# A change to a kernel

A Trainium2 kernel in Tile for eight cores. Each change is traced through the code before it is run; then its result is given, and at the end why.

## The inputs

From the reference program:

~~~python
D_MODEL = 1024
BATCH = 1
SEQ = 2048
DEPTH = 1
HEAD_DIM = 64
D_ATTN = D_MODEL // 2
D_RWKV = D_MODEL - D_ATTN
N_Q_HEADS = D_ATTN // HEAD_DIM
N_KV_HEADS = max(1, N_Q_HEADS // 4)
Q_PER_KV = N_Q_HEADS // N_KV_HEADS
D_KV = N_KV_HEADS * HEAD_DIM
WINDOW = 128
BLOCK = 128
N_BUCKETS = 32
MAX_DISTANCE = 128
N_RWKV_HEADS = D_RWKV // HEAD_DIM
LORA_DECAY = 64
LORA_ICLR = 64
LORA_GATE = 128
RWKV_COLS = 3 * D_RWKV + LORA_DECAY + LORA_ICLR + LORA_GATE
RWKV_SPLITS = (D_RWKV, 2 * D_RWKV, 3 * D_RWKV, 3 * D_RWKV + LORA_DECAY, 3 * D_RWKV + LORA_DECAY + LORA_ICLR)
D_IN = D_ATTN + 2 * D_KV + RWKV_COLS
D_FF = 4 * D_MODEL
CONV_WIDTH = 3
NORM_EPS = 1e-6
GN_EPS = 64e-5
NEG_INF = -1e30
kernel_name = "hymba_swa_sink_rwkv7_convffn_sandwich"
_drawn_inputs = setup_float32
def setup_float32(seed: int = 0) -> dict:
    key = jax.random.key(0)
    ks = jax.random.split(key, 24)
    L = DEPTH
    nrm = lambda k, shape, s: jax.random.normal(k, shape, jnp.float32) * s
    return {
        "x": jax.random.normal(ks[0], (BATCH, SEQ, D_MODEL), jnp.float32),
        "norm_mix_pre": 1.0 + nrm(ks[1], (L, D_MODEL), 0.02),
        "norm_mix_post": 1.0 + nrm(ks[2], (L, D_MODEL), 0.02),
        "norm_ffn_pre": 1.0 + nrm(ks[3], (L, D_MODEL), 0.02),
        "norm_ffn_post": 1.0 + nrm(ks[4], (L, D_MODEL), 0.02),
        "w_in": nrm(ks[5], (L, D_MODEL, D_IN), D_MODEL ** -0.5),
        "rel_bias": nrm(ks[6], (N_BUCKETS, N_Q_HEADS), 0.5),
        "sinks": nrm(ks[7], (L, N_Q_HEADS), 0.5),
        "rwkv_shift_mix": jax.random.uniform(ks[8], (L, RWKV_COLS), jnp.float32),
        "w0": jax.random.uniform(ks[9], (L, D_RWKV), jnp.float32, -5.0, 0.0),
        "w_decay_up": nrm(ks[10], (L, LORA_DECAY, D_RWKV), 0.5 * LORA_DECAY ** -0.5),
        "a0": nrm(ks[11], (L, D_RWKV), 0.1),
        "w_iclr_up": nrm(ks[12], (L, LORA_ICLR, D_RWKV), 0.5 * LORA_ICLR ** -0.5),
        "w_gate_up": nrm(ks[13], (L, LORA_GATE, D_RWKV), LORA_GATE ** -0.5),
        "k_k": 0.85 + nrm(ks[14], (L, D_RWKV), 0.05),
        "k_a": 1.0 + nrm(ks[15], (L, D_RWKV), 0.05),
        "r_k": nrm(ks[16], (L, N_RWKV_HEADS, HEAD_DIM), 0.1),
        "ln_x_g": 1.0 + nrm(ks[17], (L, D_RWKV), 0.02),
        "ln_x_b": nrm(ks[18], (L, D_RWKV), 0.02),
        "w_out": nrm(ks[19], (L, D_MODEL, D_MODEL), D_MODEL ** -0.5),
        "w_ffn_up": nrm(ks[20], (L, D_MODEL, 2 * D_FF), D_MODEL ** -0.5),
        "conv_w": nrm(ks[21], (L, CONV_WIDTH, 2 * D_FF), CONV_WIDTH ** -0.5),
        "conv_b": nrm(ks[22], (L, 2 * D_FF), 0.02),
        "w_ffn_down": nrm(ks[23], (L, D_FF, D_MODEL), D_FF ** -0.5),
    }
def setup_float32(seed=0):
    import zlib
    import numpy as np
    out = dict(_drawn_inputs(seed))
    spreads = {}
    factors = {'norm_mix_post': 3.38,
     'norm_ffn_pre': 3.603,
     'norm_ffn_post': 17.528,
     'sinks': 43.048,
     'ln_x_g': 3.685,
     'ln_x_b': 3.771,
     'conv_b': 3.479}
    for name, (base, spread) in spreads.items():
        noise = np.random.default_rng([zlib.crc32(name.encode()), seed]).standard_normal(out[name].shape)
        drawn = base * np.exp(spread * noise) if base else spread * noise
        out[name] = __import__('jax').numpy.asarray(drawn.astype(out[name].dtype))
    for name, factor in factors.items():
        out[name] = (out[name] * factor).astype(out[name].dtype)
    return out
def setup_inputs():
    return {k: jnp.asarray(v).astype(jnp.bfloat16) for k, v in setup_float32(0).items()}
~~~

## The kernel

This version passes the check below. Parts that the changes do not touch are left out, as marked.

~~~python
import numpy as np
import concourse.bass as bass
import concourse.tile as tile
from concourse import mybir
BF = mybir.dt.bfloat16
F32 = mybir.dt.float32
AF = mybir.ActivationFunctionType
ALU = mybir.AluOpType
AX = mybir.AxisListType
GROUP = [list(range(8))]
KAPPA = float(np.exp(-0.5))
NEG = -1e30
def input_shard_spec():
    return {}
def _constants():
    ident = np.eye(128, dtype=np.float32)
    bones = np.kron(np.eye(2), np.ones((64, 64))).astype(np.float32)
    center = ident - bones / 64.0
    i = np.arange(64)
    strict_u = np.tile((i[:, None] < i[None, :]).astype(np.float32), (2, 1))
    incl_u = np.tile((i[:, None] <= i[None, :]).astype(np.float32), (2, 1))
    strict_l = np.tile((i[:, None] > i[None, :]).astype(np.float32), (2, 1))
    eye2 = np.tile(np.eye(64, dtype=np.float32), (2, 1))
    return np.concatenate([ident, bones, bones / 64.0, center, strict_u, incl_u, -strict_l, eye2, -strict_u, -incl_u, -ident], axis=1)
# ... lines 25 to 38 left out
def kernel(tc, ins, outs):
# ... lines 40 to 50 left out
    scratch = nc.dram_tensor("bias_scratch", (128 * 3072 + 3072,), BF)
    pid = nc.partition_id()
    W = lambda n: ins[n][0]
    x_all = ins["x"][0]
    from contextlib import ExitStack
    with ExitStack() as top:
        P = top.enter_context
        per = P(tc.tile_pool(name="per", bufs=1))
        ring = P(tc.tile_pool(name="ring", bufs=2))
        psum = P(tc.tile_pool(name="psum", bufs=5, space=bass.MemoryType.PSUM))
        uid = [0]
        def T(pool, shape, dt, name):
            return pool.tile(shape, dt, name=name, tag=name)
# ... lines 64 to 66 left out
        def table(name):
            pl = nc.scalar.preload_act_table_set(name)
            for a in acts:
                tc.add_manual_dep(pl.ins, a.ins.name, order, reason="table set")
            acts.clear()
            loaded[0] = pl
        def act_fn(o_, i_, func, **kw):
            a = nc.scalar.activation(o_, i_, func, **kw)
            tc.add_manual_dep(a.ins, loaded[0].ins.name, order, reason="table set")
            acts.append(a)
        def PS(shape, dt=F32):
            uid[0] += 1
            return psum.tile(shape, dt, name="ps%d" % uid[0], tag="ps")
        def PA(shape, dt=F32):
            uid[0] += 1
            return psum.tile(shape, dt, name="pa%d" % uid[0], tag="pa", bufs=3)
# ... lines 83 to 96 left out
        epsn = T(per, [128, 4], F32, "epsn")
        hT2 = T(per, [128, 8, 258], BF, "hT2")
        mixctx = ExitStack()
        mx = mixctx.enter_context(tc.tile_pool(name="mx", bufs=1))
        mx2 = mixctx.enter_context(tc.tile_pool(name="mx2", bufs=2))
        s1ctx = ExitStack()
        s1 = s1ctx.enter_context(tc.tile_pool(name="s1", bufs=1))
        x_halo = s1.tile([128, 1024], BF, name="x_halo", tag="tC")
# ... lines 105 to 113 left out
        for n, k in (("rwkv_shift_mix", 14), ("w0", 4), ("a0", 4), ("k_k", 4), ("k_a", 4), ("r_k", 4), ("ln_x_g", 4), ("ln_x_b", 4), ("norm_mix_pre", 8), ("norm_ffn_pre", 8)):
            rows[n] = (r0, k)
            r0 += k
        def load_row(eng, n):
            r0, k = rows[n]
            src = ins[n][0]
            if n == "r_k":
                src = src.rearrange("(a b) d -> a (b d)", b=2)
            else:
                src = src.rearrange("(n p) -> n p", p=128)
            eng.dma_start(prow[r0:r0 + k, :], src)
# ... lines 125 to 130 left out
        w_rv = ring.tile([128, 8, 512], BF, name="w_rv", tag="wu")
        w_att = T(mx, [128, 8, 768], BF, "w_att")
        w_in_src = W("w_in").rearrange("(k p) n -> p k n", p=128)
        def load_w(c0, c1):
            d0 = c0 if c0 < 1024 else c0 - 512
            nc.sync.dma_start(w_rw[:, :, d0:d0 + c1 - c0], w_in_src[:, :, 768 + c0:768 + c1])
# ... lines 137 to 144 left out
        for c0 in (512, 768, 0, 256):
# ... lines 146 to 175 left out
        def rsqrt_mean(pool, ss, scale, name, n=1):
            lg = pool.tile([128, n], F32, name=name + "l", tag="rsl", bufs=4)
            rs = pool.tile([128, n], F32, name=name + "r", tag="rsr", bufs=4)
            act_fn(lg[:], ss, AF.Ln, bias=epsn[:, 0:1], scale=scale)
            act_fn(rs[:], lg[:], AF.Exp, scale=-0.5)
            return rs
        MIX, W0, A0, KK, KA, RK, LG, LB, NM, NF = 0, 14, 18, 22, 26, 30, 34, 38, 42, 50
        hT = T(mx, [128, 8, 384], BF, "hT")
        def norm_t(src, dst, gain0, flag=None, after=None):
            junk = mx2.tile([128, 1024], BF, name="h", tag="h")
            ss = mx2.tile([128, 1], F32, name="ss", tag="ss")
            sq_ = nc.scalar.activation(junk[:], src, AF.Square, accum_out=ss[:])
            if after is not None:
                tc.add_manual_dep(sq_.ins, after.ins.name, order, reason="both row scales first")
            rs = rsqrt_mean(mx2, ss[:], 1.0 / 1024, "n")
            dg = mx2.tile([128, 128], BF, name="dg", tag="dg")
# ... lines 192 to 206 left out
            for q, tp in enumerate(tps):
                for k in range(4):
                    c = gain0 + q * 4 + k
                    nc.scalar.activation(dst[:, q * 4 + k, 0:127], tp[:, k, 0:127], AF.Identity, scale=par[:, c:c + 1])
        pp = PA([128, 64], BF)
        nc.tensor.transpose(pp[:, 0:58], prow[:], ident[0:58, 0:58])
        nc.vector.tensor_copy(par[:, 0:58], pp[:, 0:58])
        pcf = T(mx, [128, 2], F32, "pcf")
        nc.vector.tensor_copy(pcf[:], pc[:])
        norm_t(x_own[:, 0], hT[:, :, 128:256], NM)
        norm_t(x_own[:, 1], hT[:, :, 256:384], NM)
        norm_t(x_halo[:], hT[:, :, 0:128], NM, pcf[:, 0:1])
        omm = T(mx, [128, 14], F32, "omm")
        nc.vector.tensor_scalar(omm[:], par[:, MIX:MIX + 14], -1.0, 1.0, ALU.mult, ALU.add)
        oka = T(s1, [128, 4], F32, "oka")
        nc.vector.tensor_scalar(oka[:], par[:, KA:KA + 4], -1.0, 1.0, ALU.mult, ALU.add)
        brk = T(mx, [128, 4, 128], BF, "brk")
        for p in range(4):
            nc.vector.tensor_scalar(brk[:, p], sl["bones"], par[:, RK + p:RK + p + 1], None, ALU.mult)
        table("sigmoid_and_others")
        def shifted(m, dst):
            ps = (PS if m >= 12 or 4 <= m < 8 else PA)([128, 257])
            w, c = (w_rv, m - 8) if 8 <= m < 12 else (w_rw, m if m < 8 else m - 4)
            for k in range(8):
                m_ = nc.tensor.matmul(ps[:], w[:, k, c * 128:(c + 1) * 128], hT[:, k, 127:384], start=(k == 0), stop=(k == 7))
            tmp = mx2.tile([128, 256], F32, name="shtmp", tag="shtmp")
            nc.scalar.activation(tmp[:], ps[:, 1:257], AF.Identity, scale=omm[:, m:m + 1])
            nc.vector.scalar_tensor_tensor(dst, ps[:, 0:256], par[:, MIX + m:MIX + m + 1], tmp[:], ALU.mult, ALU.add)
            return m_
        f2 = lambda t: t.rearrange("p a b -> p (a b)")
        v16 = lambda t: t[:].rearrange("p a (c b) -> p (a c) b", b=64)
        H = lambda hp: slice(hp * 64, hp * 64 + 64)
        L1 = T(s1, [128, 256], BF, "L1")
        L2 = T(mx, [128, 256], BF, "L2")
        kT = T(s1, [128, 4, 256], BF, "kT")
        rT = T(s1, [128, 4, 256], BF, "rT")
        vT = T(mx, [128, 4, 256], BF, "vT")
        byhand = ExitStack()
# ... lines 245 to 248 left out
        cs = T(s1, [128, 1024], F32, "cs")
        kkr = T(s1, [128, 4, 256], BF, "kkr")
        sqk = s1.tile([128, 4, 256], BF, name="sqk", tag="tB")
        rn = s1.tile([128, 4, 256], BF, name="rn", tag="tC")
        kp = T(s1, [128, 4, 256], BF, "kp")
        PP = T(s1, [128, 16, 65], BF, "PP")
        Pi = T(s1, [128, 16, 64], BF, "Pi")
        PT = T(mx, [128, 16], F32, "PT")
        nc.gpsimd.memset(PP[:, :, 0:1], 1.0)
        def keys(p):
            shifted(4 + p, kT[:, p])
            nc.vector.tensor_scalar(kkr[:, p], kT[:, p], par[:, KK + p:KK + p + 1], None, ALU.mult)
        def low_rank(p):
            ps = PS([128, 2, 256])
            nc.tensor.matmul(ps[:, 0], wdp[:, p * 128:(p + 1) * 128], L1[:], start=True, stop=True)
            nc.tensor.matmul(ps[:, 1], wap[:, p * 128:(p + 1) * 128], L1[:], start=True, stop=True)
            act_fn(thw[:, p], ps[:, 0], AF.Sigmoid, bias=par[:, W0 + p:W0 + p + 1])
            act_fn(tha[:, p], ps[:, 1], AF.Sigmoid, bias=par[:, A0 + p:A0 + p + 1])
        def decay(p):
            nc.vector.tensor_tensor_scan(cs[:, p * 256:(p + 1) * 256], f2(seg16[:])[:, 0:256], thw[:, p], 0.0, ALU.mult, ALU.add)
        shifted(12, L1[:])
        act_fn(L1[0:64], L1[0:64], AF.Tanh)
        shifted(13, L2[:])
        keys(0)
        low_rank(0)
        low_rank(1)
        keys(1)
        decay(0)
        low_rank(2)
        decay(1)
        nc.gpsimd.tensor_tensor(sqk[:, 0:2], kkr[:, 0:2], kkr[:, 0:2], ALU.mult)
        keys(2)
        low_rank(3)
        decay(2)
        keys(3)
        decay(3)
        nc.gpsimd.tensor_tensor(sqk[:, 2:4], kkr[:, 2:4], kkr[:, 2:4], ALU.mult)
        act_fn(L2[:], L2[:], AF.Sigmoid)
        table("natural_log_exp_and_others")
        csv = cs[:].rearrange("p (a b) -> p a b", b=64)
        act_fn(Pi[:], csv, AF.Exp, scale=KAPPA)
        shifted(0, rT[:, 0])
        shifted(1, rT[:, 1])
        def key_norm(q):
            ps = PS([128, 512])
            nc.tensor.matmul(ps[:], sl["bones"], f2(sqk[:, 2 * q:2 * q + 2]), start=True, stop=True)
            lgt = T(s1, [128, 512], F32, "lgt%d" % q)
            nc.vector.tensor_scalar(lgt[:], ps[:], 1e-24, None, ALU.max)
            act_fn(lgt[:], lgt[:], AF.Ln, scale=float(2.0 ** 20))
            act_fn(f2(rn[:, 2 * q:2 * q + 2]), lgt[:], AF.Exp, scale=-0.5, bias=epsn[:, 2:3])
        key_norm(0)
        key_norm(1)
        Bt = T(mx, [128, 16, 64], BF, "Bt")
        Kt = T(mx, [128, 16, 64], BF, "Kt")
        AR = T(mx, [128, 4, 2, 2, 128], BF, "AR")
        ar6 = AR[:].rearrange("q p a m (d b) -> q (p a) m d b", d=2)
        e5 = lambda t: t[:].rearrange("q p (a d b) -> q (p a) d b", d=2, b=64)
        p5 = lambda lo: PP[:, :, lo:lo + 64].rearrange("q (x d) b -> q x d b", d=2)
        kk = T(s1, [128, 4, 256], BF, "kk")
        aPi = T(s1, [128, 4, 256], BF, "aPi")
        nc.vector.tensor_tensor(v16(aPi), v16(tha), Pi[:], ALU.mult)
        for p in range(4):
            nc.vector.tensor_scalar(kp[:, p], tha[:, p], par[:, KA + p:KA + p + 1], oka[:, p:p + 1], ALU.mult, ALU.add)
        act_fn(PP[:, :, 1:65], csv, AF.Exp, scale=-KAPPA)
        shifted(2, rT[:, 2])
        shifted(3, rT[:, 3])
        act_fn(PT[:], csv[:, :, 63], AF.Exp, scale=-KAPPA)
        nc.vector.tensor_tensor(kk[:], kkr[:], rn[:], ALU.mult)
        nc.vector.tensor_tensor(Bt[:], v16(kk), v16(aPi), ALU.mult)
        nc.vector.tensor_tensor(ar6[:, :, 0], e5(kk), p5(0), ALU.mult)
        nc.vector.tensor_tensor(ar6[:, :, 1], e5(rT), p5(1), ALU.mult)
        nc.vector.tensor_tensor(kp[:], kp[:], kT[:], ALU.mult)
        nc.vector.tensor_tensor(Kt[:], v16(kp), Pi[:], ALU.mult)
        rk = T(mx, [128, 4, 256], BF, "rk")
        nc.gpsimd.tensor_tensor(rk[:], rT[:], kp[:], ALU.mult)
        wkd = T(mx, [128, 8, 2, 2, 64], BF, "wkd")
        for k in range(8):
            nc.gpsimd.tensor_copy(wkd[:, k], w_att[:, k, 512:640].rearrange("p (g d) -> p g d", g=2).unsqueeze(2).broadcast_to([128, 2, 2, 64]))
        pcn = T(mx, [128, 128], BF, "pcn")
        nc.gpsimd.tensor_copy(pcn[:], pc[:, 1:2].broadcast_to([128, 128]))
        brow = T(mx, [8, 384], BF, "brow")
        bias1 = T(mx, [128, 8, 256], BF, "bias1")
        def bias_rows():
            ps = PA([8, 384])
            nc.tensor.matmul(ps[:], rb[:], oh[:], start=True, stop=True)
            nc.vector.tensor_tensor(brow[:], ps[:], ohn[:], ALU.add)
            nc.gpsimd.dma_start(bass.AP(scratch, 0, [[384, 8], [3072, 128], [1, 384]]), brow[:].unsqueeze(1).broadcast_to([8, 128, 384]))
            nc.gpsimd.dma_start(bias1[:], bass.AP(scratch, 127, [[3071, 128], [384, 8], [1, 256]]))
        def conv_params():
            cp_ = PA([128, 256], BF)
            for j in range(2):
                nc.tensor.transpose(cp_[:, j * 128:(j + 1) * 128], crow[:, j, :], ident)
            nc.vector.tensor_copy(cpar[:], cp_[:])
        XA = [T(mx, [128, 2, 4, 128], BF, "XA%d" % c) for c in range(2)]
# ... lines 343 to 349 left out
        def weave_proj():
            for j in range(4):
                ps = PA([128, 256])
                for k in range(8):
                    nc.tensor.matmul(ps[:], w_att[:, k, j * 128:(j + 1) * 128], hT[:, k, 128:384], start=(k == 0), stop=(k == 7))
                nc.scalar.activation(qz[0:64, j, 0, :], ps[0:64, :], AF.Identity, scale=0.125)
                nc.scalar.activation(qz[64:128, j, 1, :], ps[64:128, :], AF.Identity, scale=0.125)
                yield
            for g in range(2):
                ps = PA([128, 384])
                for k in range(8):
                    nc.tensor.matmul(ps[:], wkd[:, k, g].rearrange("p a d -> p (a d)"), hT[:, k, :], start=(k == 0), stop=(k == 7))
                nc.scalar.copy(akT[:, g], ps[:])
                yield
            for t in range(3):
                ps = PA([128, 128])
                for k in range(8):
                    nc.tensor.matmul(ps[:], hT[:, k, t * 128:(t + 1) * 128], w_att[:, k, 640:768], start=(k == 0), stop=(k == 7))
                nc.scalar.copy(avt[:, t].rearrange("p (g a d) -> p g a d", g=2, a=2), ps[:].rearrange("p (g d) -> p g d", g=2).unsqueeze(2).broadcast_to([128, 2, 2, 64]))
                yield
        soft = {}
        def weave_scores():
            for b in (1, 0):
                mm = T(s2, [128, 8], F32, "mm%d" % b)
                nm = T(s2, [128, 8], F32, "nm%d" % b)
                sm = T(s2, [128, 8], F32, "sm%d" % b)
                Pm = T(s2, [128, 8, 256], BF, "Pm%d" % b)
                for j in range(4):
                    ps = PA([128, 2, 256])
                    for g in range(2):
                        nc.tensor.matmul(ps[:, g], qz[:, j, g, b * 128:(b + 1) * 128], akT[:, j // 2, b * 128:b * 128 + 256], start=True, stop=False)
                        nc.tensor.matmul(ps[:, g], ident, bias1[:, j * 2 + g, :], start=False, stop=(b == 1))
                        if b == 0:
                            nc.tensor.matmul(ps[:, g, 0:128], ident, pcn[:], start=False, stop=True)
                    yield
                    h2_ = slice(j * 2, j * 2 + 2)
                    nc.vector.tensor_reduce(mm[:, h2_], ps[:], AX.X, ALU.max)
                    nc.vector.tensor_tensor(mm[:, h2_], mm[:, h2_], sinks[:, h2_], ALU.max)
                    nc.vector.tensor_scalar(nm[:, h2_], mm[:, h2_], -1.0, None, ALU.mult)
                    for g in range(2):
                        i = j * 2 + g
                        act_fn(Pm[:, i], ps[:, g], AF.Exp, bias=nm[:, i:i + 1], accum_out=sm[:, i:i + 1])
                sk = T(s2, [128, 8], F32, "sk%d" % b)
                nc.vector.tensor_tensor(sk[:], nm[:], sinks[:], ALU.add)
                act_fn(sk[:], sk[:], AF.Exp)
                nc.vector.tensor_tensor(sm[:], sm[:], sk[:], ALU.add)
                nc.vector.reciprocal(sm[:], sm[:])
                soft[b] = (Pm, sm)
        def normalise(b, eng):
            Pm, sm = soft[b]
            if eng is nc.gpsimd:
                eng.tensor_tensor(Pm[:], Pm[:], sm[:].unsqueeze(2).broadcast_to([128, 8, 256]), ALU.mult)
                return
            for i in range(8):
                eng.tensor_scalar(Pm[:, i], Pm[:, i], sm[:, i:i + 1], None, ALU.mult)
        def weave_values(b):
            Pm = soft[b][0]
            tps, pss = [], []
            for g in range(2):
                tp = PA([128, 2, 4, 128], BF)
                for kb in range(2):
                    for j in range(4):
                        nc.tensor.transpose(tp[:, kb, j, :], Pm[:, g * 4 + j, kb * 128:(kb + 1) * 128], ident)
                tps.append(tp)
            yield
            for g in range(2):
                ptb = mx2.tile([128, 2, 512], BF, name="ptb", tag="ptb")
                nc.scalar.copy(ptb[:, 0], tps[g][:, 0].rearrange("p b c -> p (b c)"))
                nc.vector.tensor_copy(ptb[:, 1], tps[g][:, 1].rearrange("p b c -> p (b c)"))
                ps = PA([128, 512])
                for kb in range(2):
                    nc.tensor.matmul(ps[:], avt[:, b + kb, g * 128:(g + 1) * 128], ptb[:, kb], start=(kb == 0), stop=(kb == 1))
                pss.append(ps)
            yield
            for g in range(2):
                for hp in range(2):
                    (nc.vector.tensor_copy if hp else nc.scalar.copy)(attnT[H(hp), 2 * g:2 * g + 2, b * 128:(b + 1) * 128], pss[g][H(hp), :].rearrange("p (j h q) -> p j h q", j=2, h=2)[:, :, hp])
        def warm(n):
            ps = PS([128, 512])
            for _ in range(n):
                nc.tensor.matmul(ps[:], ident, cst[:, 0:512], start=True, stop=True)
        def weave_gate():
            for q in range(2):
                ps = PA([128, 512])
                for i in range(2):
                    nc.tensor.matmul(ps[:, i * 256:(i + 1) * 256], brk[:, 2 * q + i], rk[:, 2 * q + i], start=True, stop=True)
                nc.vector.tensor_tensor(f2(G2[:, 2 * q:2 * q + 2]), ps[:], f2(vT[:, 2 * q:2 * q + 2]), ALU.mult)
                yield
            for p in range(4):
                nc.gpsimd.tensor_scalar(G2[:, p], G2[:, p], par[:, LB + p:LB + p + 1], None, ALU.add)
                nc.gpsimd.tensor_scalar(G1[:, p], gate[:, p], par[:, LG + p:LG + p + 1], None, ALU.mult)
            nc.gpsimd.tensor_tensor(G2[:], G2[:], gate[:], ALU.mult)
            yield
        wproj = weave_proj()
        def go(w, n=1):
            for _ in range(n):
                next(w, None)
        go(wproj, 2)
        def gate_rows():
            for q in range(2):
                ps = PA([128, 2, 256])
                for i in range(2):
                    p = q * 2 + i
                    nc.tensor.matmul(ps[:, i], wgp[:, p * 128:(p + 1) * 128], L2[:], start=True, stop=True)
                nc.scalar.copy(gate[:, q * 2:q * 2 + 2], ps[:])
        s1ctx.close()
        s2ctx = ExitStack()
        s2 = s2ctx.enter_context(tc.tile_pool(name="s2", bufs=1, reuse_waits="tile"))
        attnT = T(s2, [128, 4, 256], BF, "attnT")
        wattn = weave_scores()
# ... lines 460 to 464 left out
        wo_a = T(s2, [128, 4, 1024], BF, "wo_a")
        wo_r = T(s2, [128, 4, 1024], BF, "wo_r")
# ... lines 467 to 471 left out
        def chunk_systems(g):
# ... lines 473 to 492 left out
            NT[g] = s2.tile([128, 4, 64], BF, name="NT%d%d" % g, tag="NT%d%d" % g, bufs=2)
            nc.vector.tensor_tensor(NT[g][:], LQb[g][:, :, 0:64], e4, ALU.add)
            cur[g] = (Ln_[g][:], LQb[g][:, :, 0:64])
        def square(g, it, eng):
# ... lines 497 to 506 left out
            pw = s2.tile([128, 4, 128], BF, name="pw%d%d" % g, tag="pw%d%d" % g, bufs=2)
# ... lines 508 to 511 left out
        def extend(g, pn):
            ns = PS([128, 4, 64])
            for p in range(4):
                for cp in range(2):
                    s = H(cp)
                    nc.tensor.matmul(ns[s, p, :], pn[s, p, :], NT[g][s, p, :], start=True, stop=True)
            nt = s2.tile([128, 4, 64], BF, name="NT%d%d" % g, tag="NT%d%d" % g, bufs=2)
            nc.vector.tensor_tensor(nt[:], ns[:], NT[g][:], ALU.add)
            NT[g] = nt
        def token_major(src_of, dst, rhs=None):
            ps = PA([128, 4, 128], BF if rhs is None else F32)
            for p in range(4):
                if rhs is None:
                    nc.tensor.transpose(ps[:, p, :], src_of(p), ident)
                else:
                    nc.tensor.matmul(ps[:, p, :], src_of(p), rhs, start=True, stop=True)
            nc.scalar.copy(dst, ps[:])
        ch = lambda t, cj: (lambda p: t[:, p * 4 + cj * 2:p * 4 + cj * 2 + 2, :].rearrange("q a b -> q (a b)"))
        def a_values(g):
            cj, hp = g
            ps = PS([128, 4, 64])
            for p in range(4):
                for cp in range(2):
                    s = H(cp)
                    nc.tensor.matmul(ps[s, p, :], LQk[g][s, p, 0:64], Vtk[s, cj, p, H(hp)], start=True, stop=True)
            nc.scalar.copy(XA[cj][:, hp, :, 64:128], ps[:])
# ... lines 538 to 588 left out
        def transition(c):
            cj, cp = c // 2, c % 2
            s = H(cp)
            ds = PS([128, 4, 128])
            for p in range(4):
                for hp in range(2):
                    g, h = (cj, hp), H(hp)
                    b_ = Btk[s, cj, p, h]
                    eye = sl["eye2"][s]
                    if c == 0:
                        nc.tensor.matmul(ds[h, p, 0:64], b_, WY[g][s, p, 0:64], start=True, stop=False)
                    else:
                        nc.tensor.matmul(ds[h, p, 0:64], WY[g][s, p, 0:64], b_, start=True, stop=False)
                    nc.tensor.matmul(ds[h, p, 0:64], eye, eye, start=False, stop=True)
                    nc.tensor.matmul(ds[h, p, 64:128], b_, WY[g][s, p, 64:128], start=True, stop=False)
                    nc.tensor.matmul(ds[h, p, 64:128], Ktk[s, cj, p, h], Vtk[s, cj, p, h], start=False, stop=True)
            if c == 0:
                EZs[1] = T(s2, [128, 4, 128], BF, "EZ1")
                scaled(EZs[1][:], ds[:], 0, 128)
            else:
                U[c] = T(s2, [128, 4, 128], BF, "U%d" % c)
                nc.scalar.copy(U[c][:], ds[:])
        def step(c):
            es = PS([128, 4, 128])
            for p in range(4):
                for hp in range(2):
                    h = H(hp)
                    nc.tensor.matmul(es[h, p, :], U[c][h, p, 0:64], EZs[c][h, p, :], start=True, stop=False)
                    nc.tensor.matmul(es[h, p, 64:128], ident[h, h], U[c][h, p, 64:128], start=False, stop=True)
            return es
        def unit_ops(c):
            cj, cp = c // 2, c % 2
            s = H(cp)
            qs = PS([128, 4, 128])
            for p in range(4):
                for hp in range(2):
                    g = (cj, hp)
                    h = H(hp)
                    Wm, Ym = WY[g][s, p, 0:64], WY[g][s, p, 64:128]
                    nc.tensor.matmul(qs[h, p, 0:64], Wm, LQb[g][s, p, 64:128], start=True, stop=True)
                    nc.tensor.matmul(qs[h, p, 64:128], Ym, LQb[g][s, p, 64:128], start=True, stop=False)
                    nc.tensor.matmul(qs[h, p, 64:128], Vtk[s, cj, p, h], LQk[g][s, p, 64:128], start=False, stop=True)
            if c == 0:
                nc.vector.tensor_tensor(Q2[:, :, 0:64], qs[:, :, 0:64], ARc(0), ALU.add)
            else:
                QT[c] = T(s2, [128, 4, 64], BF, "QT%d" % c)
                nc.vector.tensor_tensor(QT[c][:], qs[:, :, 0:64], ARc(c), ALU.add)
            nc.scalar.copy(Oloc[:, :, c * 64:(c + 1) * 64], qs[:, :, 64:128])
        def outputs(c):
            EZ = EZs[c]
            qs = PS([128, 4, 128])
            for p in range(4):
                for hp in range(2):
                    h = H(hp)
                    nc.tensor.matmul(qs[h, p, 0:64], EZ[h, p, 0:64], QT[c][h, p, :], start=True, stop=True)
                    nc.tensor.matmul(qs[h, p, 64:128], EZ[h, p, 64:128], QT[c][h, p, :], start=True, stop=True)
            nc.scalar.copy(Q2[:, :, c * 64:(c + 1) * 64], qs[:, :, 0:64])
            ol = Oloc[:, :, c * 64:(c + 1) * 64]
            nc.vector.tensor_tensor(ol, qs[:, :, 64:128], ol, ALU.add)
        send = T(s2, [128, 4, 128], BF, "send")
        transition(0)
        transition(1)
        transition(2)
        go(wproj, 1)
        for c in range(1, 4):
            es = step(c)
            if c < 3:
                EZs[c + 1] = T(s2, [128, 4, 128], BF, "EZ%d" % (c + 1))
                scaled(EZs[c + 1][:], es[:], c, 128)
                if c == 1:
                    transition(3)
                    unit_ops(0)
                    go(wproj, 1)
                else:
                    unit_ops(1)
                    go(wproj, 1)
            else:
                ee = T(s2, [128, 4, 64], BF, "EE")
                scaled(ee[:], es[:, :, 0:64], c, 64)
                scaled(send[:, :, 64:128], es[:, :, 64:128], c, 64)
                et = PS([128, 4, 64])
                for p in range(4):
                    for hp in range(2):
                        h = H(hp)
# ... lines 673 to 676 left out
        zv = Zall[:].rearrange("q r (p b) -> q r p b", p=4)
        nc.gpsimd.memset(Zall[:, 0], 0.0)
        with tc.collective(replica_groups=GROUP, shared_outs=[every[:]], sems=1) as cc:
            (recv,) = cc.sems
            inc = cc.remote_dma_broadcast_einops(every[:], send[:].rearrange("p a b -> p (a b)"), remote_sem=recv, repeat="R p f -> S p R f")
            unit_ops(2)
            unit_ops(3)
            go(wproj, 2)
            outputs(1)
            go(wattn, 1)
            outputs(2)
            go(wattn, 1)
            outputs(3)
            go(wattn, 1)
            warm(3)
            cc.wait_inc(recv, inc, acquire=[every[:]])
        ev = every[:].rearrange("q r (p b) -> q r p b", p=4)
        nc.vector.tensor_copy(zv[:, 1], ev[:, 0, :, 64:128])
        for j in range(1, 7):
            zs = PS([128, 4, 64])
            for p in range(4):
                for hp in range(2):
                    h = H(hp)
                    nc.tensor.matmul(zs[h, p, :], ev[h, j, p, 0:64], zv[h, j, p, :], start=True, stop=True)
            nc.vector.tensor_tensor(zv[:, j + 1], zs[:], ev[:, j, :, 64:128], ALU.add)
            if j == 1:
                warm(2)
            elif j < 6:
                go(wattn, 1)
                if j == 3:
                    normalise(1, nc.gpsimd)
            else:
                warm(2)
        Z0 = T(s2, [128, 4, 64], BF, "Z0")
        nc.vector.tensor_copy(Z0[:].rearrange("p a b -> p (a b)"), Zall[:, bass.ds(pid, 1), :].rearrange("p a b -> p (a b)"))
        rwT = T(s2, [128, 4, 256], BF, "rwT")
        gn = []
        for q in range(2):
            ps = PS([128, 2, 256])
            for i in range(2):
                p = q * 2 + i
# ... lines 718 to 720 left out
            ob = mx2.tile([128, 512], BF, name="ob", tag="ob")
            nc.vector.tensor_tensor(ob[:], ps[:].rearrange("p a b -> p (a b)"), f2(Oloc[:, 2 * q:2 * q + 2]), ALU.add)
            gn.append(ob)
        vss = []
        go(wattn, 9)
        wv = {1: weave_values(1)}
        go(wv[1], 1)
        for q in range(2):
            sqo = mx2.tile([128, 512], BF, name="sqo", tag="sqo")
            nc.scalar.activation(sqo[:], gn[q][:], AF.Square)
            vs = PS([128, 512])
            nc.tensor.matmul(vs[:], sl["bmean"], sqo[:], start=True, stop=True)
            vss.append(vs)
        normalise(0, nc.vector)
        wv[0] = weave_values(0)
        mos = {t: [None, None] for t in range(2)}
        def half_out(t, lhs, w, first):
            for hf in range(2):
                if first:
                    mos[t][hf] = PS([128, 512])
                for j in range(4):
                    nc.tensor.matmul(mos[t][hf][:], lhs[:, j, t * 128:(t + 1) * 128], w[:, j, hf * 512:(hf + 1) * 512], start=(first and j == 0), stop=(not first and j == 3))
        for q in range(2):
            lg = mx2.tile([128, 512], F32, name="lgg", tag="lgg")
            act_fn(lg[:], vss[q][:], AF.Ln, bias=epsn[:, 1:2])
            rg = mx2.tile([128, 512], BF, name="rg", tag="rg")
            act_fn(rg[:], lg[:], AF.Exp, scale=-0.5)
            nc.vector.tensor_tensor(gn[q][:], gn[q][:], f2(G1[:, 2 * q:2 * q + 2]), ALU.mult)
            nc.vector.tensor_tensor(rg[:], rg[:], gn[q][:], ALU.mult)
            nc.vector.tensor_tensor(f2(rwT[:, 2 * q:2 * q + 2]), rg[:], f2(G2[:, 2 * q:2 * q + 2]), ALU.add)
            if q == 0:
                go(wv[1], 1)
                go(wv[0], 1)
        go(wv[1], 1)
        go(wv[0], 1)
        half_out(1, attnT, wo_a, True)
        half_out(1, rwT, wo_r, False)
        go(wv[0], 1)
        half_out(0, attnT, wo_a, True)
        half_out(0, rwT, wo_r, False)
        def split_rsqrt(parts, out_name):
            ssp = mx2.tile([128, 2], F32, name="ssp", tag="ssp", bufs=4)
            b0 = mx2.tile([128, 1], F32, name="b0", tag="sst", bufs=4)
            for hf, src in enumerate(parts):
                sqm = mx2.tile([128, 512], BF, name="sqm", tag="sqo")
                nc.scalar.activation(sqm[:], src, AF.Square, accum_out=ssp[:, hf:hf + 1])
                if hf == 0:
                    nc.vector.tensor_scalar(b0[:], ssp[:, 0:1], 1.0 / 1024, 1e-6, ALU.mult, ALU.add)
            lg = mx2.tile([128, 1], F32, name=out_name + "l", tag="rsl", bufs=4)
            rs = mx2.tile([128, 1], F32, name=out_name + "r", tag="rsr", bufs=4)
            act_fn(lg[:], ssp[:, 1:2], AF.Ln, bias=b0[:], scale=1.0 / 1024)
            act_fn(rs[:], lg[:], AF.Exp, scale=-0.5)
            return rs
        halves = (slice(0, 512), slice(512, 1024))
        def residual(t, rs, hf):
            f = halves[hf]
            xt = mx2.tile([128, 512], BF, name="xt", tag=("rg" if hf else "ob"))
            nc.vector.scalar_tensor_tensor(xt[:], mos[t][hf][:], rs[:], gpost[:, f], ALU.mult, ALU.mult)
            nc.vector.tensor_tensor(x2[:, t, f], xt[:], x_own[:, t, f], ALU.add)
        dgs = {t: mx2.tile([128, 128], BF, name="dg", tag="dg") for t in (1, 0)}
# ... lines 781 to 785 left out
        residual(0, m0, 0)
        nc.vector.tensor_scalar(dgs[1][:], ident, n1[:], None, ALU.mult)
        residual(0, m0, 1)
        n0 = split_rsqrt([x2[:, 0, f] for f in halves], "n0")
        warm(14)
        for t in (1, 0):
            if t == 0:
                nc.vector.tensor_scalar(dgs[0][:], ident, n0[:], None, ALU.mult)
                warm(4)
            for q in range(2):
                tp = (PA if t else PS)([128, 4, 128])
                for k in range(4):
                    nc.tensor.matmul(tp[:, k, :], x2[:, t, (q * 4 + k) * 128:(q * 4 + k + 1) * 128], dgs[t][:], start=True, stop=True)
                g = par[:, NF + q * 4:NF + q * 4 + 4].unsqueeze(2)
                nc.vector.tensor_tensor(hT2[:, q * 4:q * 4 + 4, 2 + t * 128:130 + t * 128], tp[:], g.broadcast_to([128, 4, 128]), ALU.mult)
            if t == 1:
                halo = T(s2, [128, 8, 2], BF, "halo")
                nc.vector.tensor_copy(halo[:], hT2[:, :, 256:258])
                hall = T(s2, [128, 8, 16], BF, "hall")
                ccx = ExitStack()
                cc = ccx.enter_context(tc.collective(replica_groups=GROUP, shared_outs=[hall[:]], sems=1))
                (recv,) = cc.sems
                inc = cc.remote_dma_broadcast_einops(hall[:], f2(halo[:]), remote_sem=recv, repeat="R p f -> S p R f")
        table("gelu_apprx_tanh_and_others")
        cc.wait_inc(recv, inc, acquire=[hall[:]])
        ccx.close()
        nc.vector.tensor_scalar(hT2[:, :, 0:2], hall[:, bass.ds((pid + 7) % 8, 1), :].rearrange("p a (k c) -> p (a k) c", c=2), pcf[:, 0:1], None, ALU.mult)
        byhand.close()
        s2ctx.close()
        wus = W("w_ffn_up").rearrange("(k p) n -> p k n", p=128)
        wu = []
        def up_chunk(i, pool, n):
            w = pool.tile([128, 8, 2, 256], BF, name="wu%d" % i, tag="wu", bufs=n)
            for gv in range(2):
                nc.sync.dma_start(w[:, :, gv, :], wus[:, :, gv * 4096 + i * 256:gv * 4096 + (i + 1) * 256])
            wu.append(w)
        for i in range(2):
            up_chunk(i, ring, 2)
        mixctx.close()
        ff = P(tc.tile_pool(name="ff", bufs=1))
        ff2 = P(tc.tile_pool(name="ff2", bufs=2))
        for i in range(2, 16):
            up_chunk(i, ff, 3)
        wds = W("w_ffn_down").rearrange("(c f p) n -> c p f n", p=128, f=4)
        wd = []
        for i in range(8):
            w = T(ff, [128, 4, 1024], BF, "wd%d" % i)
            nc.sync.dma_start(w[:], wds[i])
            wd.append(w)
        act = T(ff, [128, 32, 256], BF, "act")
        for f in range(32):
            ys = []
            for gv in range(2):
                m = gv * 32 + f
                ps = PS([128, 258])
                for k in range(8):
                    nc.tensor.matmul(ps[:], wu[f // 2][:, k, gv, (f % 2) * 128:(f % 2) * 128 + 128], hT2[:, k, :], start=(k == 0), stop=(k == 7))
                y = ff2.tile([128, 256], F32, name="y%d" % gv, tag="y%d" % gv, bufs=3)
                nc.scalar.activation(y[:], ps[:, 2:258], AF.Identity, scale=cpar[:, 128 + m:129 + m], bias=cpar[:, 192 + m:193 + m])
                nc.vector.scalar_tensor_tensor(y[:], ps[:, 1:257], cpar[:, 64 + m:65 + m], y[:], ALU.mult, ALU.add)
                yb = ff2.tile([128, 256], F32 if gv == 0 else BF, name="yb%d" % gv, tag="yb%d" % gv, bufs=3)
                nc.vector.scalar_tensor_tensor(yb[:], ps[:, 0:256], cpar[:, m:m + 1], y[:], ALU.mult, ALU.add)
                ys.append(yb)
            ga = ff2.tile([128, 256], BF, name="ga", tag="ga", bufs=3)
            act_fn(ga[:], ys[0][:], AF.Gelu_apprx_tanh)
            nc.vector.tensor_tensor(act[:, f], ga[:], ys[1][:], ALU.mult)
        table("natural_log_exp_and_others")
        for t in range(2):
            fo = [PS([128, 512]) for _ in range(2)]
            ssp = ff2.tile([128, 2], F32, name="fssp", tag="fssp")
            mg = T(ff, [128, 1024], BF, "mg%d" % t)
            for hf in range(2):
# ... lines 858 to 860 left out
                sqm = ff2.tile([128, 512], BF, name="fsq", tag="fsq")
                nc.scalar.activation(sqm[:], fo[hf][:], AF.Square, accum_out=ssp[:, hf:hf + 1])
                if hf == 0:
                    b0 = ff2.tile([128, 1], F32, name="fb0", tag="fb0")
                    nc.vector.tensor_scalar(b0[:], ssp[:, 0:1], 1.0 / 1024, 1e-6, ALU.mult, ALU.add)
                nc.vector.tensor_tensor(mg[:, fs], fo[hf][:], gpost2[:, fs], ALU.mult)
            lg = ff2.tile([128, 1], F32, name="flg", tag="flg")
            rs = ff2.tile([128, 1], F32, name="frs", tag="frs")
# ... lines 869 to 882 left out
~~~

## The check

Each version is built for the chip and then run in the instruction-level simulator with its race detector on. The run must end, and the outputs must be finite and agree with the reference within bounds. A version can fail by a data race, a semaphore race, a deadlock, NaN or inf, wrong values, a read of memory that it has not written, or a refusal by the build. The simulator fills memory that was never written with NaN and refuses most reads of bytes that still belong to an earlier tile. Tile gives a tile its slot at its first write; tiles of one tag take their slots in the order in which the code first writes them, while other ready work may be reordered; a deadlock over slots is found when the kernel is built.

## Change 1, to the kernel above

~~~diff
--- before.py
+++ after.py
@@ -224,15 +224,21 @@
         for p in range(4):
             nc.vector.tensor_scalar(brk[:, p], sl["bones"], par[:, RK + p:RK + p + 1], None, ALU.mult)
         table("sigmoid_and_others")
-        def shifted(m, dst):
+        def shift_mm(m):
             ps = (PS if m >= 12 or 4 <= m < 8 else PA)([128, 257])
             w, c = (w_rv, m - 8) if 8 <= m < 12 else (w_rw, m if m < 8 else m - 4)
             for k in range(8):
-                m_ = nc.tensor.matmul(ps[:], w[:, k, c * 128:(c + 1) * 128], hT[:, k, 127:384], start=(k == 0), stop=(k == 7))
+                nc.tensor.matmul(ps[:], w[:, k, c * 128:(c + 1) * 128], hT[:, k, 127:384], start=(k == 0), stop=(k == 7))
+            return ps
+        def shift_mix(m, ps, dst, eng=None):
             tmp = mx2.tile([128, 256], F32, name="shtmp", tag="shtmp")
-            nc.scalar.activation(tmp[:], ps[:, 1:257], AF.Identity, scale=omm[:, m:m + 1])
+            if eng is None:
+                nc.scalar.activation(tmp[:], ps[:, 1:257], AF.Identity, scale=omm[:, m:m + 1])
+            else:
+                eng.tensor_scalar(tmp[:], ps[:, 1:257], omm[:, m:m + 1], None, ALU.mult)
             nc.vector.scalar_tensor_tensor(dst, ps[:, 0:256], par[:, MIX + m:MIX + m + 1], tmp[:], ALU.mult, ALU.add)
-            return m_
+        def shifted(m, dst):
+            shift_mix(m, shift_mm(m), dst)
         f2 = lambda t: t.rearrange("p a b -> p (a b)")
         v16 = lambda t: t[:].rearrange("p a (c b) -> p (a c) b", b=64)
         H = lambda hp: slice(hp * 64, hp * 64 + 64)
@@ -266,38 +272,38 @@
             act_fn(tha[:, p], ps[:, 1], AF.Sigmoid, bias=par[:, A0 + p:A0 + p + 1])
         def decay(p):
             nc.vector.tensor_tensor_scan(cs[:, p * 256:(p + 1) * 256], f2(seg16[:])[:, 0:256], thw[:, p], 0.0, ALU.mult, ALU.add)
+        def sq_keys(q):
+            nc.vector.tensor_tensor(sqk[:, 2 * q:2 * q + 2], kkr[:, 2 * q:2 * q + 2], kkr[:, 2 * q:2 * q + 2], ALU.mult)
         shifted(12, L1[:])
         act_fn(L1[0:64], L1[0:64], AF.Tanh)
         shifted(13, L2[:])
         keys(0)
         low_rank(0)
+        decay(0)
         low_rank(1)
         keys(1)
-        decay(0)
+        decay(1)
+        sq_keys(0)
         low_rank(2)
-        decay(1)
-        nc.gpsimd.tensor_tensor(sqk[:, 0:2], kkr[:, 0:2], kkr[:, 0:2], ALU.mult)
         keys(2)
+        decay(2)
         low_rank(3)
-        decay(2)
         keys(3)
+        sq_keys(1)
         decay(3)
-        nc.gpsimd.tensor_tensor(sqk[:, 2:4], kkr[:, 2:4], kkr[:, 2:4], ALU.mult)
         act_fn(L2[:], L2[:], AF.Sigmoid)
         table("natural_log_exp_and_others")
         csv = cs[:].rearrange("p (a b) -> p a b", b=64)
-        act_fn(Pi[:], csv, AF.Exp, scale=KAPPA)
-        shifted(0, rT[:, 0])
-        shifted(1, rT[:, 1])
+        lgts = []
         def key_norm(q):
             ps = PS([128, 512])
             nc.tensor.matmul(ps[:], sl["bones"], f2(sqk[:, 2 * q:2 * q + 2]), start=True, stop=True)
             lgt = T(s1, [128, 512], F32, "lgt%d" % q)
             nc.vector.tensor_scalar(lgt[:], ps[:], 1e-24, None, ALU.max)
-            act_fn(lgt[:], lgt[:], AF.Ln, scale=float(2.0 ** 20))
-            act_fn(f2(rn[:, 2 * q:2 * q + 2]), lgt[:], AF.Exp, scale=-0.5, bias=epsn[:, 2:3])
-        key_norm(0)
-        key_norm(1)
+            lgts.append(lgt)
+        def key_rsqrt(q):
+            act_fn(lgts[q][:], lgts[q][:], AF.Ln, scale=float(2.0 ** 20))
+            act_fn(f2(rn[:, 2 * q:2 * q + 2]), lgts[q][:], AF.Exp, scale=-0.5, bias=epsn[:, 2:3])
         Bt = T(mx, [128, 16, 64], BF, "Bt")
         Kt = T(mx, [128, 16, 64], BF, "Kt")
         AR = T(mx, [128, 4, 2, 2, 128], BF, "AR")
@@ -306,16 +312,26 @@
         p5 = lambda lo: PP[:, :, lo:lo + 64].rearrange("q (x d) b -> q x d b", d=2)
         kk = T(s1, [128, 4, 256], BF, "kk")
         aPi = T(s1, [128, 4, 256], BF, "aPi")
+        rps = [shift_mm(p) for p in range(1)]
+        key_norm(0)
+        rps.append(shift_mm(1))
+        key_norm(1)
+        act_fn(Pi[:], csv, AF.Exp, scale=KAPPA)
+        shift_mix(0, rps[0], rT[:, 0], nc.vector)
+        key_rsqrt(0)
         nc.vector.tensor_tensor(v16(aPi), v16(tha), Pi[:], ALU.mult)
+        rps += [shift_mm(2), shift_mm(3)]
+        shift_mix(1, rps[1], rT[:, 1], nc.vector)
+        key_rsqrt(1)
         for p in range(4):
             nc.vector.tensor_scalar(kp[:, p], tha[:, p], par[:, KA + p:KA + p + 1], oka[:, p:p + 1], ALU.mult, ALU.add)
         act_fn(PP[:, :, 1:65], csv, AF.Exp, scale=-KAPPA)
-        shifted(2, rT[:, 2])
-        shifted(3, rT[:, 3])
-        act_fn(PT[:], csv[:, :, 63], AF.Exp, scale=-KAPPA)
         nc.vector.tensor_tensor(kk[:], kkr[:], rn[:], ALU.mult)
         nc.vector.tensor_tensor(Bt[:], v16(kk), v16(aPi), ALU.mult)
         nc.vector.tensor_tensor(ar6[:, :, 0], e5(kk), p5(0), ALU.mult)
+        shift_mix(2, rps[2], rT[:, 2])
+        shift_mix(3, rps[3], rT[:, 3])
+        act_fn(PT[:], csv[:, :, 63], AF.Exp, scale=-KAPPA)
         nc.vector.tensor_tensor(ar6[:, :, 1], e5(rT), p5(1), ALU.mult)
         nc.vector.tensor_tensor(kp[:], kp[:], kT[:], ALU.mult)
         nc.vector.tensor_tensor(Kt[:], v16(kp), Pi[:], ALU.mult)
@@ -359,8 +375,9 @@
                 ps = PA([128, 384])
                 for k in range(8):
                     nc.tensor.matmul(ps[:], wkd[:, k, g].rearrange("p a d -> p (a d)"), hT[:, k, :], start=(k == 0), stop=(k == 7))
+                    if k in (3, 7):
+                        yield
                 nc.scalar.copy(akT[:, g], ps[:])
-                yield
             for t in range(3):
                 ps = PA([128, 128])
                 for k in range(8):
@@ -395,13 +412,11 @@
                 nc.vector.tensor_tensor(sm[:], sm[:], sk[:], ALU.add)
                 nc.vector.reciprocal(sm[:], sm[:])
                 soft[b] = (Pm, sm)
-        def normalise(b, eng):
+        def normalise(b):
             Pm, sm = soft[b]
-            if eng is nc.gpsimd:
-                eng.tensor_tensor(Pm[:], Pm[:], sm[:].unsqueeze(2).broadcast_to([128, 8, 256]), ALU.mult)
-                return
-            for i in range(8):
-                eng.tensor_scalar(Pm[:, i], Pm[:, i], sm[:, i:i + 1], None, ALU.mult)
+            nc.gpsimd.tensor_tensor(Pm[:, 4:8], Pm[:, 4:8], sm[:, 4:8].unsqueeze(2).broadcast_to([128, 4, 256]), ALU.mult)
+            for i in range(4):
+                nc.vector.tensor_scalar(Pm[:, i], Pm[:, i], sm[:, i:i + 1], None, ALU.mult)
         def weave_values(b):
             Pm = soft[b][0]
             tps, pss = [], []
@@ -649,7 +664,6 @@
         transition(0)
         transition(1)
         transition(2)
-        go(wproj, 1)
         for c in range(1, 4):
             es = step(c)
             if c < 3:
@@ -658,14 +672,13 @@
                 if c == 1:
                     transition(3)
                     unit_ops(0)
-                    go(wproj, 1)
                 else:
-                    unit_ops(1)
                     go(wproj, 1)
             else:
                 ee = T(s2, [128, 4, 64], BF, "EE")
                 scaled(ee[:], es[:, :, 0:64], c, 64)
                 scaled(send[:, :, 64:128], es[:, :, 64:128], c, 64)
+                go(wproj, 1)
                 et = PS([128, 4, 64])
                 for p in range(4):
                     for hp in range(2):
@@ -679,16 +692,12 @@
         with tc.collective(replica_groups=GROUP, shared_outs=[every[:]], sems=1) as cc:
             (recv,) = cc.sems
             inc = cc.remote_dma_broadcast_einops(every[:], send[:].rearrange("p a b -> p (a b)"), remote_sem=recv, repeat="R p f -> S p R f")
+            unit_ops(1)
             unit_ops(2)
             unit_ops(3)
-            go(wproj, 2)
+            go(wproj, 3)
+            go(wattn, 1)
             outputs(1)
-            go(wattn, 1)
-            outputs(2)
-            go(wattn, 1)
-            outputs(3)
-            go(wattn, 1)
-            warm(3)
             cc.wait_inc(recv, inc, acquire=[every[:]])
         ev = every[:].rearrange("q r (p b) -> q r p b", p=4)
         nc.vector.tensor_copy(zv[:, 1], ev[:, 0, :, 64:128])
@@ -699,14 +708,14 @@
                     h = H(hp)
                     nc.tensor.matmul(zs[h, p, :], ev[h, j, p, 0:64], zv[h, j, p, :], start=True, stop=True)
             nc.vector.tensor_tensor(zv[:, j + 1], zs[:], ev[:, j, :, 64:128], ALU.add)
-            if j == 1:
-                warm(2)
-            elif j < 6:
+            if j < 3:
+                outputs(j + 1)
+                go(wproj, 1)
+            else:
                 go(wattn, 1)
-                if j == 3:
-                    normalise(1, nc.gpsimd)
-            else:
-                warm(2)
+            if j == 6:
+                go(wattn, 1)
+                normalise(1)
         Z0 = T(s2, [128, 4, 64], BF, "Z0")
         nc.vector.tensor_copy(Z0[:].rearrange("p a b -> p (a b)"), Zall[:, bass.ds(pid, 1), :].rearrange("p a b -> p (a b)"))
         rwT = T(s2, [128, 4, 256], BF, "rwT")
@@ -722,17 +731,14 @@
             nc.vector.tensor_tensor(ob[:], ps[:].rearrange("p a b -> p (a b)"), f2(Oloc[:, 2 * q:2 * q + 2]), ALU.add)
             gn.append(ob)
         vss = []
-        go(wattn, 9)
-        wv = {1: weave_values(1)}
-        go(wv[1], 1)
         for q in range(2):
             sqo = mx2.tile([128, 512], BF, name="sqo", tag="sqo")
             nc.scalar.activation(sqo[:], gn[q][:], AF.Square)
             vs = PS([128, 512])
+            go(wattn, 1)
             nc.tensor.matmul(vs[:], sl["bmean"], sqo[:], start=True, stop=True)
             vss.append(vs)
-        normalise(0, nc.vector)
-        wv[0] = weave_values(0)
+        go(wproj, 1)
         mos = {t: [None, None] for t in range(2)}
         def half_out(t, lhs, w, first):
             for hf in range(2):
@@ -740,6 +746,8 @@
                     mos[t][hf] = PS([128, 512])
                 for j in range(4):
                     nc.tensor.matmul(mos[t][hf][:], lhs[:, j, t * 128:(t + 1) * 128], w[:, j, hf * 512:(hf + 1) * 512], start=(first and j == 0), stop=(not first and j == 3))
+        wv = {b: weave_values(b) for b in (1, 0)}
+        go(wv[1], 1)
         for q in range(2):
             lg = mx2.tile([128, 512], F32, name="lgg", tag="lgg")
             act_fn(lg[:], vss[q][:], AF.Ln, bias=epsn[:, 1:2])
@@ -749,15 +757,30 @@
             nc.vector.tensor_tensor(rg[:], rg[:], gn[q][:], ALU.mult)
             nc.vector.tensor_tensor(f2(rwT[:, 2 * q:2 * q + 2]), rg[:], f2(G2[:, 2 * q:2 * q + 2]), ALU.add)
             if q == 0:
-                go(wv[1], 1)
-                go(wv[0], 1)
-        go(wv[1], 1)
+                go(wattn, 1)
+            else:
+                go(wv[1], 2)
+        go(wattn, 1)
+        normalise(0)
+        half_out(1, rwT, wo_r, True)
+        half_out(1, attnT, wo_a, False)
         go(wv[0], 1)
-        half_out(1, attnT, wo_a, True)
-        half_out(1, rwT, wo_r, False)
-        go(wv[0], 1)
-        half_out(0, attnT, wo_a, True)
-        half_out(0, rwT, wo_r, False)
+        half_out(0, rwT, wo_r, True)
+        go(wv[0], 2)
+        half_out(0, attnT, wo_a, False)
+        wus = W("w_ffn_up").rearrange("(k p) n -> p k n", p=128)
+        wu = []
+        def up_chunk(i, pool, n):
+            w = pool.tile([128, 8, 2, 256], BF, name="wu%d" % i, tag="wu", bufs=n)
+            for gv in range(2):
+                nc.sync.dma_start(w[:, :, gv, :], wus[:, :, gv * 4096 + i * 256:gv * 4096 + (i + 1) * 256])
+            wu.append(w)
+        for i in range(2):
+            up_chunk(i, ring, 2)
+        def up_mm(ps, f, gv, c0, c1):
+            for k in range(8):
+                nc.tensor.matmul(ps[:, c0:c1], wu[f // 2][:, k, gv, (f % 2) * 128:(f % 2) * 128 + 128], hT2[:, k, c0:c1], start=(k == 0), stop=(k == 7))
+        ups = {}
         def split_rsqrt(parts, out_name):
             ssp = mx2.tile([128, 2], F32, name="ssp", tag="ssp", bufs=4)
             b0 = mx2.tile([128, 1], F32, name="b0", tag="sst", bufs=4)
@@ -787,13 +810,14 @@
         nc.vector.tensor_scalar(dgs[1][:], ident, n1[:], None, ALU.mult)
         residual(0, m0, 1)
         n0 = split_rsqrt([x2[:, 0, f] for f in halves], "n0")
-        warm(14)
         for t in (1, 0):
             if t == 0:
+                for i in range(6):
+                    ups[i] = (PA if i == 0 else PS)([128, 258])
+                    up_mm(ups[i], i // 2, i % 2, 130, 258)
                 nc.vector.tensor_scalar(dgs[0][:], ident, n0[:], None, ALU.mult)
-                warm(4)
             for q in range(2):
-                tp = (PA if t else PS)([128, 4, 128])
+                tp = PA([128, 4, 128])
                 for k in range(4):
                     nc.tensor.matmul(tp[:, k, :], x2[:, t, (q * 4 + k) * 128:(q * 4 + k + 1) * 128], dgs[t][:], start=True, stop=True)
                 g = par[:, NF + q * 4:NF + q * 4 + 4].unsqueeze(2)
@@ -812,15 +836,6 @@
         nc.vector.tensor_scalar(hT2[:, :, 0:2], hall[:, bass.ds((pid + 7) % 8, 1), :].rearrange("p a (k c) -> p (a k) c", c=2), pcf[:, 0:1], None, ALU.mult)
         byhand.close()
         s2ctx.close()
-        wus = W("w_ffn_up").rearrange("(k p) n -> p k n", p=128)
-        wu = []
-        def up_chunk(i, pool, n):
-            w = pool.tile([128, 8, 2, 256], BF, name="wu%d" % i, tag="wu", bufs=n)
-            for gv in range(2):
-                nc.sync.dma_start(w[:, :, gv, :], wus[:, :, gv * 4096 + i * 256:gv * 4096 + (i + 1) * 256])
-            wu.append(w)
-        for i in range(2):
-            up_chunk(i, ring, 2)
         mixctx.close()
         ff = P(tc.tile_pool(name="ff", bufs=1))
         ff2 = P(tc.tile_pool(name="ff2", bufs=2))
@@ -837,9 +852,12 @@
             ys = []
             for gv in range(2):
                 m = gv * 32 + f
-                ps = PS([128, 258])
-                for k in range(8):
-                    nc.tensor.matmul(ps[:], wu[f // 2][:, k, gv, (f % 2) * 128:(f % 2) * 128 + 128], hT2[:, k, :], start=(k == 0), stop=(k == 7))
+                if 2 * f + gv in ups:
+                    ps = ups[2 * f + gv]
+                    up_mm(ps, f, gv, 0, 130)
+                else:
+                    ps = PS([128, 258])
+                    up_mm(ps, f, gv, 0, 258)
                 y = ff2.tile([128, 256], F32, name="y%d" % gv, tag="y%d" % gv, bufs=3)
                 nc.scalar.activation(y[:], ps[:, 2:258], AF.Identity, scale=cpar[:, 128 + m:129 + m], bias=cpar[:, 192 + m:193 + m])
                 nc.vector.scalar_tensor_tensor(y[:], ps[:, 1:257], cpar[:, 64 + m:65 + m], y[:], ALU.mult, ALU.add)
~~~

### Trace

1. Hunks in order.
   - `shifted` is split into `shift_mm` (PSUM tag "pa" or "ps") and `shift_mix` (tag "shtmp", optionally on VectorE). It no longer returns `m_`.
   - Decay and key squares are reordered. `sqk` moves from GpSimd to VectorE.
   - `key_norm` is split into `key_norm` and `key_rsqrt`, with `rps` holding "pa" tiles.
   - `weave_proj` yields inside its key accumulation.
   - `normalise(b)` is split between GpSimd and VectorE.
   - The `go` calls, `unit_ops(1)` and `outputs(2)`, `outputs(3)` move around the collective and the Z loop.
   - The output projection does `rwT` first, then `attnT`.
   - `up_chunk` for i = 0, 1 moves up (ring tag "wu").
   - Six `ups` tiles are begun on columns 130:258 and finished in the FFN. The `warm` calls go.

2. Shift tiles. m = 0..3 all take "pa", three slots, and four are written. The order is `rps[0]`, `rps[1]`, then `shift_mix(0, rps[0], rT[:, 0], nc.vector)`, then `shift_mm(2)`, `shift_mm(3)`. Could the fourth wait on a later reader? It needs the slot of `rps[0]`, whose two readers precede it and need only the matmuls of m=0. `shift_mix(1)` comes after, but nothing before it needs the slot of `rps[1]`. No cycle.

3. New VectorE form: `eng.tensor_scalar(tmp[:], ps[:, 1:257], omm[:, m:m + 1], None, ALU.mult)`. It has one PSUM tensor, an fp32 [128,1] scalar and an fp32 SBUF output. The Trainium skill allows VectorE one tensor input from PSUM, and the following `scalar_tensor_tensor` also has only `ps` there. The value equals `scale * in`, as the ScalarE form gave.

4. Producers before readers in the key part.
   - `sq_keys(0)` follows `keys(0)` and `keys(1)`; `sq_keys(1)` follows `keys(2)` and `keys(3)`. Both halves of `sqk` exist before `key_norm(q)`.
   - `decay(p)` always follows `low_rank(p)`, and all four precede `act_fn(Pi[:], csv, ...)`.
   - `rn` is written by `key_rsqrt(0)` and `(1)` before `nc.vector.tensor_tensor(kk[:], kkr[:], rn[:], ALU.mult)`.
   - `rT` is complete at `shift_mix(3, ...)`, before the `ar6[:, :, 1]` line and before `rk`.
   - Ln and Exp in `key_rsqrt` follow `table("natural_log_exp_and_others")` through `act_fn`.

5. The dropped `return m_`: every printed caller ignores it. The remaining calls for m = 8..11 are in left-out lines, so nothing printed shows a use.

6. `weave_proj` now has 4 + 4 + 3 = 11 yields, against 9 before. The printed calls of the passing code were 2+1+1+1+2 = 7, so two more must lie in left-out lines for `avt[:, 2]` to be written at all. With those two, j = 0..3 are done before the chain.
   - c = 2 gives g0 k0..3; c = 3 gives g0 k4..7.
   - `go(wproj, 3)` gives the `akT[:, 0]` copy plus g1 k0..3, then g1 k4..7, then the `akT[:, 1]` copy plus t = 0.
   - Z-loop trips j = 1, 2 give t = 1, t = 2. The last `go(wproj, 1)` exhausts the generator.
   
   If the hidden calls are more, everything is merely earlier.

7. Does suspending an accumulation break it? g0's tile stays open while `step(3)` and others run. Those use "ps" tiles, and each live tile has its own bank, so another `start=True` cannot clear its bits. One "pa" slot is held, and two remain.

8. `weave_scores` calls.
   - The collective gives b1 j0, reading `akT[:, 0]` from step 6.
   - Trips j = 3, 4, 5, 6 give b1 j1, j2, j3, then the end of b1 with b0 j0.
   - The extra call at j = 6 gives b0 j1, so `soft[1]` exists at `normalise(1)`.
   - The vss loop gives b0 j2, j3. The q = 0 call resumes a ninth time and sets `soft[0]`. A further call is empty, then `normalise(0)` runs.
   
   `weave_values` reads `soft[b]` at its first `next`, so building both generators early is harmless.

9. "pa" slots there. Before `go(wv[1], 1)` one tile (b0 j3) is open. The two `tp` tiles make three, which is full. At q = 0 `go(wattn, 1)` emits the readers of b0 j3. Only then does `go(wv[1], 2)` take its `ps` in that slot, and the second `ps` in that of `tps[0]`, already copied to `ptb`. The slot does not wait on a later line. `wv[0]` gets three resumes and starts with free slots.

10. `normalise`: GpSimd takes `Pm[:, 4:8]` with `sm[:, 4:8]` broadcast to [128,4,256]; VectorE takes rows 0..3. All operands are SBUF and disjoint, and together they cover all eight heads once. The transposes follow.

11. Chain values. `unit_ops(1)` writes `QT[1]` and Oloc 64:128 before `outputs(1)`. `unit_ops(2)` and `(3)` precede the Z loop, where j = 1, 2 call `outputs(2)`, `outputs(3)`. `EZs[2]` and `EZs[3]` were made at c = 1, 2. All Q2 and Oloc parts precede the `gn` loop, whose matmuls are left out.

12. Output projection: `half_out(1, rwT, wo_r, True)` starts and `half_out(1, attnT, wo_a, False)` stops. Token tile 1 reads attnT columns 128:256, written by the third `next` of `wv[1]`; token tile 0 reads 0:128 after `go(wv[0], 2)`. Four `mos` tiles sit in five "ps" slots, as `vss` has been read.

13. `up_chunk` moved: `ring` has two "wu" slots, and `w_rv` is the only other printed user, with its reads in the shift work long before. Tiles 0 and 1 serve f = 0..3. `up_mm(ups[i], i // 2, ...)` with i up to 5 needs f up to 2, hence `wu[1]` at most. `wus` and `wu` are still defined for i = 2..15.

14. `ups` slots. "pa": two `tp` for t = 1, `ups[0]`, two `tp` for t = 0. The latter two reuse the first two, whose `hT2` readers are already emitted. "ps": `ups[1..5]` fill all five after the last printed `mos` readers, `residual(0, m0, 1)` among them. Does any "ps" tile get written before they free up? `tp = PA(...)` is now used for both t, and no warm remains there. In the FFN f = 0..2 create no new tile; f = 3 waits on `ups[1]`, read at f = 0. No deadlock follows.

15. Values of `ups`. t = 1 writes hT2 columns 2+128 to 258, that is 130:258, exactly what the early matmuls read. The late ones read 0:130, written by t = 0 (2:130) and the halo (0:2). The second `start=True` clears the bits of the whole bank while 130:258 holds finished sums. Per the Trainium skill only bits are cleared; data stays readable, and no further matmul touches those columns. The same holds in `low_rank`, where `ps[:, 1]` starts after `ps[:, 0]`. The readers `ps[:, 2:258]` etc. follow both groups, and the tile is 1032 bytes, inside one bank.

16. Ranking: no printed line yields a fault. The riskiest new access is the two-part `ups` bank held across the halo exchange. It is closed by `up_mm(ps, f, gv, 0, 130)` writing only columns disjoint from 130:258, and by `PA` serving the intervening `tp`. The left-out uses of `shifted` and of `go` remain a residual doubt. The forecast is a pass.

Verdict before the run: it passes the check (chance of passing: 86 in 100).

### Result

The version passed the check.

## Why change 1 passed

A near version read memory that it had not written, or went out of bounds:

~~~text
concourse.bass_interp.WorkerFailure: Worker process crashed during simulation: 1 (exit code 1), 2 (exit code 1), 3 (exit code 1), 4 (exit code 1), 5 (exit code 1), 6 (exit code 1), 7 (exit code 1), 8 (exit code 1)
Worker 1 raised RuntimeError: Attempt to read data for sbuf tensor avt_501 (id: 95) accessed memory that's uninitialized
(The other workers' errors are in this exception's `raised`, and on stderr.)
~~~

From that version to this one:

~~~diff
--- before.py
+++ after.py
@@ -379,5 +379,4 @@
                         yield
                 nc.scalar.copy(akT[:, g], ps[:])
-                yield
             for t in range(3):
                 ps = PA([128, 128])
~~~

`weave_proj` runs only when `go(wproj, n)` resumes it, and `next(w, None)` neither complains nor finishes it if calls are too few. The deciding rule comes from the code: `avt[:, 2]` is written only if resumes reach the `t = 2` trip.

The printed calls now give 2+1+1+3+2+1 = 10. The passing kernel before had 9 yields and 7 printed resumes, so at least 2 resumes must lie in left-out lines. With the two yields at `if k in (3, 7):` replacing the yield after the copy, the generator has 4+4+3 = 11 yields, and the eleventh resume writes `avt[:, 2]`.

The near version kept the `yield` after `nc.scalar.copy(akT[:, g], ps[:])`. That makes 4+6+3 = 13 yields, so the `t = 2` copy needs the thirteenth resume. Its failure means fewer than 13 resumes occur, so, if the left-out calls are unchanged, they supply exactly 2, 12 in all. The last write is then `avt[:, 1]`.

`weave_values(1)` reads `avt[:, b + kb, ...]` at `kb = 1`, the unwritten block. The message names `avt_501` as uninitialized; it does not name the block, so block 2 is likely. Dropping that yield leaves one resume spare.

On a chip. No chip run of this version is shown, and a pass in the simulator leaves that open.

The trace in hindsight. The forecast was right. Step 6 decided it: it counted 11 yields against 9, took 7 printed resumes as proof of two unseen ones, and followed the generator to `avt[:, 2]` before any value matmul. 

The near run settles step 6's open doubt about "more" hidden calls: if the left-out calls are unchanged, there are exactly two, so 12 resumes serve 11 yields. Where those two sit remains unseen. Step 5 rested on left-out callers for m = 8..11, and step 13 on unseen reads of `w_rv`; the pass shows neither broke the check. Step 11 left the `gn` matmuls unread.

To carry over. When a change adds or moves yields in a hand-driven generator of instructions, recount the resumes from every call site against the yields, and confirm that the last write is reached before its first reader.
